# A change to a kernel

A Trainium2 kernel in Tile. Each change is traced through the code before it is run; then its result is given, and at the end why.

## The inputs

From the reference program:

~~~python
D_MODEL = 1024
BATCH = 1
SEQ = 256
DEPTH = 1
ATT_Q_HEADS = 8
ATT_KV_HEADS = 2
ATT_HEAD_DIM = 64
WINDOW = 128
ATT_BLOCK = 128
GLA_HEADS = 4
GLA_DK = 64
GLA_DV = 128
GLA_GATE_RANK = 16
GLA_GATE_NORMALIZER = 16.0
GLA_CHUNK = 64
N_EXPERTS = 32
TOP_K = 4
D_EXPERT = 1024
SWIGLU_LIMIT = 7.0
SWIGLU_ALPHA = 1.702
MOE_BLOCK = 128
NORM_EPS = 1e-6
ATT_WIDTH = ATT_Q_HEADS * ATT_HEAD_DIM
ATT_KV_WIDTH = ATT_KV_HEADS * ATT_HEAD_DIM
GLA_K_WIDTH = GLA_HEADS * GLA_DK
GLA_V_WIDTH = GLA_HEADS * GLA_DV
MIX_WIDTH = ATT_WIDTH + GLA_V_WIDTH
IN_SPLITS = (ATT_WIDTH, ATT_KV_WIDTH, ATT_KV_WIDTH, GLA_K_WIDTH, GLA_K_WIDTH, GLA_V_WIDTH, GLA_V_WIDTH, GLA_GATE_RANK)
IN_WIDTH = 2 * ATT_WIDTH + 2 * ATT_KV_WIDTH + 2 * GLA_K_WIDTH + 2 * GLA_V_WIDTH + GLA_GATE_RANK - ATT_WIDTH
D_FF = 2816
A_HEADS = 8
A_HEAD_DIM = 64
A_WIDTH = A_HEADS * A_HEAD_DIM
MOBA_BLOCK = 256
MOBA_TOPK = 3
Q_CHUNK = 64
G_GROUPS = 8
G_CHUNK = 128
G_WIDTH = 512
G_GROUP_DIM = G_WIDTH // G_GROUPS
def setup_inputs(seed=0):
    out = dict(first_inputs(seed))
    for name, value in second_inputs(seed + 1).items():
        if name != "x":
            out[name + "_2"] = value
    return out
def setup_inputs(seed=0):
    import zlib
    import numpy as np
    out = dict(_drawn_inputs(seed))
    spreads = {}
    factors = {'g_post_mix': 4.626,
     'g_post_ffn': 8.0,
     'g_gla_norm': 2.715,
     'sinks': 4.359,
     'b_router': 3.606,
     'b_mlp1': 7.807,
     'b_mlp2': 8.0,
     'ffn1_norm_2': 2.792,
     'mix_norm_2': 2.812,
     'gmlp_ln_g_2': 8.0,
     'gmlp_ln_b_2': 45.82,
     'gmlp_b_s_2': 3.798,
     'b_gate_2': 8.0,
     'ffn2_norm_2': 3.149}
    for name, (base, spread) in spreads.items():
        noise = np.random.default_rng([zlib.crc32(name.encode()), seed]).standard_normal(out[name].shape)
        drawn = base * np.exp(spread * noise) if base else spread * noise
        out[name] = __import__('jax').numpy.asarray(drawn.astype(out[name].dtype))
    for name, factor in factors.items():
        out[name] = (out[name] * factor).astype(out[name].dtype)
    return out
~~~

## The kernel

This version passes the check below. Parts that the changes do not touch are left out, as marked.

~~~python
from contextlib import ExitStack
import numpy as np
import concourse.bass as bass
import concourse.tile as tile
from concourse import mybir
from concourse.bass import ds
from concourse._compat import with_exitstack
F32 = mybir.dt.float32
F32R = mybir.dt.float32r
BF16 = mybir.dt.bfloat16
I32 = mybir.dt.int32
U32 = mybir.dt.uint32
AF = mybir.ActivationFunctionType
OP = mybir.AluOpType
# ... lines 15 to 17 left out
D = 1024
KD = D // 128
NE = 32
CAP = 64
# ... lines 22 to 27 left out
NA = 4
# ... lines 29 to 40 left out
def body(ctx: ExitStack, tc: tile.TileContext, I, out, dbg=None, n_experts=NE):
# ... lines 42 to 47 left out
    xpool = ctx.enter_context(tc.tile_pool(name="xres", bufs=1))
    ring = ctx.enter_context(tc.tile_pool(name="ring", bufs=1))
    rst = ctx.enter_context(ExitStack())
    mconst = rst.enter_context(tc.tile_pool(name="mconst", bufs=1))
    ringe = rst.enter_context(tc.tile_pool(name="ringe", bufs=1))
    b13 = mconst.tile([128, 2 * D], BF16, name="b13")
    oh3 = mconst.tile([128, NE], BF16, name="oh3")
# ... lines 55 to 61 left out
    FC = S4.enter_context(tc.tile_pool(name="first", bufs=1, side="right"))
    psA = ctx.enter_context(tc.tile_pool(name="psA", bufs=4, space=bass.MemoryType.PSUM))
    SW = ctx.enter_context(ExitStack())
    banks = {"w": SW.enter_context(tc.tile_pool(name="psW", bufs=4, space=bass.MemoryType.PSUM))}
    ctx.enter_context(tc.manual_schedule())
    def acc(name):
        return psA.tile([128, 512], F32, name=name, tag="acc")
    def wps(name):
        if len(banks) == 1:
            return banks["w"].tile([128, 512], F32, name=name, tag="w")
        tags = banks["tags"]
        tags.append(tags.pop(0))
        return banks["w"].tile([128, 512], F32, name=name, tag=tags[-1], bufs=1)
    chunks = []
    state = {"loaded": 0}
    slots = [(ring, f"chunk{i}", 10 ** 9) for i in range(NA)]
# ... lines 78 to 80 left out
    tiles = {}
# ... lines 82 to 131 left out
        for _ in range(n):
# ... lines 133 to 166 left out
    x_tok = xpool.tile([128, 2, D], F32, name="x_tok", tag="xa")
# ... lines 168 to 184 left out
        small.append((t, bass.AP(tensor=src.tensor, offset=src.offset, ap=[[0, 128], [1, n]])))
# ... lines 186 to 211 left out
    nc.gpsimd.affine_select(ident, ones, pat, OP.is_equal, 0.0, base=0, channel_multiplier=-1)
    nc.gpsimd.affine_select(upper, ones, pat, OP.is_ge, 0.0, base=0, channel_multiplier=-1)
# ... lines 214 to 253 left out
    def split(pool, src, shape, name, tag, bufs, hi_view=None):
# ... lines 255 to 259 left out
    def mm3(ps, wl, xl, nk, first=True, k0=0):
        (wh, wo), (xh, xo) = wl, xl
        for k in range(nk):
            for a, b in ((wh(k), xh[:, k0 + k, :]), (wh(k), xo[:, k0 + k, :]), (wo(k), xh[:, k0 + k, :])):
                nc.tensor.matmul(ps, a, b, start=first, stop=False, skip_group_check=True)
                first = False
# ... lines 266 to 271 left out
        for _ in range(3):
# ... lines 273 to 284 left out
        nc.scalar.activation(y, ss, AF.Sqrt, scale=scale, bias=eps_t[:, 0:1])
        nc.vector.tensor_scalar(v, ss, scale, EPS, op0=OP.mult, op1=OP.add)
# ... lines 287 to 295 left out
    class Rstd:
        def __init__(self, pool, ps, y=None):
            self.pool, self.ps, self.y = pool, ps, y
            self.p = self.part = None
        def add(self, c, square):
# ... lines 301 to 303 left out
            nc.tensor.matmul(self.p[32 * g:32 * g + 32, :T], avg, square, start=(c < 4), stop=(c >= 4),
                             tile_position=(0, 32 * g), skip_group_check=True)
# ... lines 306 to 330 left out
    def down3(banks, w, xh, xl, first):
        wh, wl = w
        for c in range(KD):
            o = banks[c // 2][:, (c % 2) * 256:(c % 2) * 256 + 256]
            cs = slice(c * 128, (c + 1) * 128)
# ... lines 336 to 343 left out
        def __init__(self, pool, bufs, ahead, high=0, tag=None):
# ... lines 345 to 404 left out
    class Normed:
# ... lines 406 to 410 left out
        def high(self, c0, c1, x=None):
            for c in range(c0, c1):
                nc.scalar.activation(self.hi[:, c, :], self.x[:, c, :] if x is None else x[:, c - c0, :], AF.Copy,
                                     scale=self.gain(c))
# ... lines 415 to 435 left out
    class Attention:
# ... lines 437 to 439 left out
        def step(self, i):
# ... lines 441 to 467 left out
            for h, b, sl in parts:
                nc.scalar.activation(S[:, h, sl], ps[h][:, sl], AF.Exp, bias=nm[:, b, h:h + 1],
                                     scale=0.125 if self.scale is None else self.scale[:, b:b + 1],
# ... lines 471 to 518 left out
    with ExitStack() as ph:
        P = ph.enter_context(tc.tile_pool(name="pre", bufs=1, side="right"))
# ... lines 521 to 536 left out
        ps = [wps("xp") for _ in range(4)]
# ... lines 538 to 616 left out
        Z = S0.enter_context(tc.tile_pool(name="att", bufs=1, side="right"))
# ... lines 618 to 713 left out
        def gla_scale():
# ... lines 715 to 720 left out
            for n in range(len(work) + 2):
# ... lines 722 to 724 left out
                if 1 <= n <= len(work):
                    _, _, a, b = work[n - 1]
                    nc.scalar.activation(ts[n - 1], a if b is None else ts[n - 1], AF.Exp)
                if n < len(work):
                    _, _, a, b = work[n]
                    ts.append(Z.tile([128, 8, 64], F32, name="gexp", tag="gexp", bufs=2))
# ... lines 731 to 771 left out
        def gla_out():
            o_sb = late["o"] = P.tile([128, 2, 4, 128], F32, name="o_sb", tag="qT")
            for b in range(2):
# ... lines 775 to 786 left out
                nc.scalar.activation(o_sb[:, b], po.rearrange("p (h v) -> p h v", h=4), AF.Copy)
                scr = Z.tile([128, 4, 128], F32, name="scr", tag="gexp", bufs=2)
                nc.scalar.activation(scr, po.rearrange("p (h v) -> p h v", h=4), AF.Square, scale=128.0 ** -0.5)
# ... lines 790 to 798 left out
        def gla_end(h):
# ... lines 800 to 803 left out
            of = Z.tile([128, T], F32, name="of", tag=("ks", "kd", "qs", "bT")[h])
            nc.vector.scalar_tensor_tensor(of, pt[:, :T], 0.5, sgT[:, h, :], op0=OP.mult, op1=OP.mult)
            nc.scalar.activation(mixh[:, 4 + h, :], of, AF.Copy)
            yield
            nc.vector.tensor_tensor(mixl[:, 4 + h, :], of, mixh[:, 4 + h, :].bitcast(F32), op=OP.subtract)
# ... lines 809 to 814 left out
        def gains():
            nc.vector.scalar_tensor_tensor(gs[:, 2, :], modT[:, 32:40], 1.0, vT[:, 16:24], op0=OP.add, op1=OP.mult)
            nc.vector.tensor_tensor(gs[:, 3, :], modT[:, 40:48], vT[:, 24:32], op=OP.mult)
            nc.vector.tensor_tensor(w_rt, w_rt, gs[:, 2, :][:, :, None].to_broadcast([128, KD, NE]), op=OP.mult)
# ... lines 819 to 838 left out
        def modulate_some(n):
            for _ in range(n):
# ... lines 841 to 844 left out
        for u in range(18):
# ... lines 846 to 850 left out
            if u < 4:
                nc.scalar.activation(qT[:, u, :], z, AF.Copy)
            elif u == 4:
                nc.scalar.activation(kT, z, AF.Copy)
            elif u == 5 or 10 <= u < 14:
                tmp = Y.tile([128, T], F32, name="vtmp", tag="vtmp", bufs=2)
                nc.scalar.activation(tmp, z, AF.Copy)
                pipe.start(later(to_tok(tmp, av if u == 5 else gv[:, :, (u - 10) * 128:(u - 9) * 128])))
            elif u < 8:
                nc.scalar.activation(gkT[:, u - 6, :], z, AF.Copy)
            elif u < 10:
                nc.scalar.activation(gqT[:, u - 8, :], z, AF.Copy, scale=0.125)
            else:
                i = u - 14
                nc.scalar.activation(sgT[:, i, :], z, AF.Tanh, scale=0.5)
# ... lines 866 to 869 left out
        S1.close()
        more_slots(rst, "ringb", NB, state["moe_end"])
        Y = rst.enter_context(tc.tile_pool(name="ringc", bufs=1))
# ... lines 873 to 877 left out
        y_ps = [acc("y") for _ in parts]
        def out_k(k, w, n):
            b, h = parts[n]
            t, cs = slice(b * 128, (b + 1) * 128), slice(h * 512, (h + 1) * 512)
            for i, (x, v) in enumerate(((mixh, w[0]), (mixl, w[0]), (mixh, w[1]))):
                nc.tensor.matmul(y_ps[n], x[:, k, t], v[:, cs], start=(k + i == 0), stop=(k + i == 9),
                                 skip_group_check=True)
        for k in range(6):
            if k == 4:
                pipe.drain()
                S0.close()
                more_slots(rst, "ringd", ND, state["moe_end"])
# ... lines 890 to 914 left out
        slots.extend((Y, f"ringc{i}", state["moe_end"]) for i in range(NC))
        load_more()
        for n, (b, h) in enumerate(parts):
            xv = x_tok[:, b, h * 512:(h + 1) * 512]
# ... lines 919 to 922 left out
    S4.close()
# ... lines 924 to 927 left out
    def plan_block():
        def reg(name):
            order[name] = len(U.items)
        def plan_ffn(n, seq):
            for f in range(NF):
                seq.append(("gu", f))
                if f == 2:
                    seq.append(("d", 0))
                if f > 1 and (n == 1 or f < NF - 2):
                    seq.append(("d", f - 1))
# ... lines 938 to 964 left out
    def swiglu(F, n, xn, seq, down, each=None, y=None):
        sp = {}
        gups = {}
        st = Stats(B, acc) if y is None else Rstd(B, acc, y)
        rs = None
        def act(f, halves=((0, 2),)):
            gu = F.tile([128, 2, T], F32, name="gu", tag="gu", bufs=2)
            s = F.tile([128, T], F32, name="fs", tag="fs", bufs=2)
            for a0, a1 in halves:
                p = gups[f][a0][:, a0 * T:a1 * T].rearrange("p (a t) -> p a t", t=T)
                nc.vector.tensor_tensor(gu[:, a0:a1, :], p,
                                        rs[:, None, :].to_broadcast([128, a1 - a0, T]), op=OP.mult)
# ... lines 977 to 984 left out
        for kind, f in seq:
            if kind == "gu":
# ... lines 987 to 1001 left out
                mm3(gups[f][1][:, T:2 * T], pair(U.get(order[("u", n, f)])), xn.pair, KD, first=last)
# ... lines 1003 to 1011 left out
    def ffn1(x, xn, x_out, gain, y):
        dps = []
        def down(f, sp):
            if not dps:
                dps.extend(acc("dn") for _ in range(4))
            down3(dps, U.get(order[("d", 1, f)]), *sp, f == 0)
        with tc.tile_pool(name="ffn1", bufs=1, side="right") as F:
            swiglu(F, 1, xn, seq1, down, y=y)
        out = Normed(B, x_out, gain)
        for b in range(5):
            if b < 4:
                cs = slice(2 * b, 2 * b + 2)
                nc.vector.scalar_tensor_tensor(x_out[:, cs, :], dps[b].rearrange("p (a t) -> p a t", a=2), 0.5,
                                               x[:, cs, :], op0=OP.mult, op1=OP.add)
# ... lines 1026 to 1029 left out
    with ExitStack() as ph:
        P = ph.enter_context(tc.tile_pool(name="moe", bufs=1, side="right"))
        more_slots(rst, "ringf", NF2, state["moe_end"])
        q1 = P.tile([128, 2, NE], F32, name="q1")
        gt2 = P.tile([128, 2, NE, 2], F32, name="gt2")
        for b in range(2):
            nc.gpsimd.tensor_copy(gt2[:, b, :, 0], tokid[:, b:b + 1].to_broadcast([128, NE]))
        nit = P.tile([128, NE], I32, name="nit")
        def select(qsl, n, w=CAP, tag="sel", bufs=2):
            sel = P.tile([128, 2, n, w], F32R, name="sel", tag=tag, bufs=bufs)
            for b in range(2):
                nc.vector.tensor_tensor(sel[:, b, 0:n, :], slot1[:, None, 0:w].to_broadcast([128, n, w]),
                                        qsl(b).to_broadcast([128, n, w]), op=OP.is_equal)
            return sel
        def gather_rows(sel, w):
            ps = []
            for q in range(2):
                p = wps("xrp")
                if q == 0:
                    for b in range(2):
                        nc.tensor.matmul(p[0:w, 0:1], sel[:, b].bitcast(F32), yt[:, b:b + 1], start=(b == 0),
                                         stop=(b == 1), skip_group_check=True)
                    yg = P.tile([128, 1], F32, name="yg", tag="yg", bufs=2)
                    nc.vector.tensor_copy(yg[0:w, :], p[0:w, 0:1])
# ... lines 1054 to 1072 stand in the diff
                for c in range(4):
                    k = 4 * q + c
                    at = p[:, c * w + i * CAP:c * w + (i + 1) * CAP]
                    if c < 2:
                        nc.scalar.activation(xg[:, k, :], at, AF.Identity, scale=gs[:, 2, k:k + 1],
                                             bias=modT[:, 24 + k:25 + k])
                    elif c == 2:
                        v = xg[:, k:k + 2, :]
                        at = p[:, c * w:4 * w].rearrange("p (c s) -> p c s", c=2)[:, :, i * CAP:(i + 1) * CAP]
                        nc.vector.tensor_tensor(v, at, gs[:, 2, k:k + 2][:, :, None].to_broadcast([128, 2, CAP]),
                                                op=OP.mult)
                        nc.vector.tensor_tensor(v, v, modT[:, 24 + k:26 + k][:, :, None].to_broadcast([128, 2, CAP]),
                                                op=OP.add)
        def gather_few(sel, w, xg):
# ... lines 1087 to 1092 left out
            for b in range(2):
                for x in (x_hi, x_lo):
                    for g in range(n):
                        nc.tensor.matmul(p[w * g:w * g + w, 0:m], ys[:, b], x[:, b, g * m:(g + 1) * m].bitcast(F32),
                                         start=(b == 0 and x is x_hi), stop=(b == 1 and x is x_lo),
                                         skip_group_check=True, tile_position=(0, w * g))
            xr = P.tile([128, 512], F32, name="xr", tag="yh", bufs=1)
            nc.scalar.activation(xr[:, 0:m], p[:, 0:m], AF.Copy)
# ... lines 1101 to 1103 left out
            for c in range(m):
                transpose(qs[c // h][:, c % h * 128:(c % h + 1) * 128], xr[:, c * 128:(c + 1) * 128])
            for c in range(m):
                at = qs[c // h][:, c % h * 128:(c % h + 1) * 128].rearrange("p (g s) -> p g s", g=n)
                if c < h:
                    to = xg.rearrange("p (g c) s -> p c g s", c=m)[:, c]
                    for v, t, op in ((at, gs[:, 2, :], OP.mult), (to, modT[:, 24:32], OP.add)):
                        t = t.rearrange("p (g c) -> p c g", c=m)[:, c, :, None].to_broadcast([128, n, w])
                        nc.vector.tensor_tensor(to, v, t, op=op)
                else:
                    for g in range(n):
                        k = m * g + c
                        nc.scalar.activation(xg[:, k, :], at[:, g], AF.Identity, scale=gs[:, 2, k:k + 1],
                                             bias=modT[:, 24 + k:25 + k])
        groups = [list(range(e, min(e + GB, n_experts))) for e in range(0, n_experts, GB)]
        def group_size(gi):
            return len(groups[gi])
        def group_select(gi):
            e0 = groups[gi][0]
            n = group_size(gi)
            return select(lambda b: q1[:, b, e0:e0 + n][:, :, None], n)
        def group_tile(gi):
            return [P.tile([128, KD, CAP], F32, name="xg", tag="xg", bufs=3) for _ in groups[gi]]
        strict = P.tile([128, 128], BF16, name="strict", tag="selx")
        nc.gpsimd.affine_select(strict, ones, pat, OP.is_gt, 0.0, base=0, channel_multiplier=-1)
        ones_b = P.tile([128, 128], BF16, name="ones_b", tag="sg")
# ... lines 1130 to 1135 stand in the diff
                for c in range(4 * h, 4 * h + 4):
                    transpose(pts[c // 2][:, (c % 2) * 256 + b * 128:(c % 2) * 256 + b * 128 + 128],
                              x_tok[:, b, c * 128:(c + 1) * 128])
            nc.scalar.activation(x1[:, 4 * h:4 * h + 2, :], pts[2 * h].rearrange("p (a t) -> p a t", a=2), AF.Copy)
            nc.vector.tensor_copy(x1[:, 4 * h + 2:4 * h + 4, :], pts[2 * h + 1].rearrange("p (a t) -> p a t", a=2))
            if h == 0:
                yt = token_rstd(P, 1)
        for c in range(KD):
            g = c % 4
            nc.tensor.matmul(pl[32 * g:32 * g + 32, :T], w_rt[:, c, :], x1[:, c, :], start=(c < 4), stop=(c >= 4),
                             tile_position=(0, 32 * g), skip_group_check=True)
        lpart = P.tile([128, T], F32, name="lpart", tag="og")
        nc.scalar.activation(lpart, pl[:, :T], AF.Copy)
        pl = wps("pl2")
        for b in range(2):
# ... lines 1151 to 1164 stand in the diff
                                           op0=OP.mult, op1=OP.add)
        v8 = P.tile([128, 2, 8], F32, name="v8")
        i8 = P.tile([128, 2, 8], U32, name="i8", tag="yh")
        if8 = P.tile([128, 2, 8], F32, name="if8", tag="yl")
        for b in range(2):
            nc.vector.max(v8[:, b, :], rt[:, b, :])
# ... lines 1171 to 1175 left out
        for b in range(2):
            nc.vector.tensor_tensor(oh[:, b], iota_e[:, None, :].to_broadcast([128, 4, NE]),
                                    if8[:, b, 0:4][:, :, None].to_broadcast([128, 4, NE]), op=OP.is_equal)
# ... lines 1179 to 1182 left out
        nc.tensor.matmul(pp[:, 0:32], strict, M[:, 0, :], start=True, stop=False, skip_group_check=True)
        nc.tensor.matmul(pp[:, 32:64], ones_b, M[:, 0, :], start=False, stop=False, skip_group_check=True)
        nc.tensor.matmul(pp[:, 32:64], strict, M[:, 1, :], start=False, stop=False, skip_group_check=True)
        nc.tensor.matmul(pp[:, 64:96], ones_b, M[:, 0, :], start=False, stop=False, skip_group_check=True)
        nc.tensor.matmul(pp[:, 64:96], ones_b, M[:, 1, :], start=False, stop=True, skip_group_check=True)
        nc.vector.scalar_tensor_tensor(q1, pp[:, 0:64].rearrange("p (b e) -> p b e", b=2), 1.0, M,
# ... lines 1189 to 1206 stand in the diff
        nc.scalar.activation(ex, ex, AF.Exp)
        og = P.tile([128, 2, 4, NE], F32, name="og", tag="og")
        nc.vector.tensor_reduce(es[:, 0, :], ex, axis=AX.X, op=OP.add)
        nc.vector.reciprocal(es[:, 1, :], es[:, 0, :])
        nc.vector.tensor_tensor(ex, ex, es[:, 1, :][:, :, None].to_broadcast([128, 2, 4]), op=OP.mult)
# ... lines 1212 to 1225 stand in the diff
            return o_ps[2 * b + h][:, c:c + m]
        def slots_of(e, sel, w, pm):
            for b in range(2):
                for c in range(128 // w):
                    nc.tensor.matmul(pm[w * c:w * c + w, 0:2], sel[:, b, :].bitcast(F32), gt2[:, b, e, :],
                                     start=(b == 0), stop=(b == 1), skip_group_check=True, tile_position=(0, w * c))
# ... lines 1232 to 1244 stand in the diff
                uv = u.rearrange("p (f s) -> p f s", s=2)
                g = P.tile([128, 256], F32, name="g", tag="g", bufs=1)
                s = P.tile([128, 256], F32, name="s", tag="s", bufs=1)
                a = a_sb[:, r, :]
                nc.vector.tensor_scalar(g, uv[:, :, 0], 7.0, None, op0=OP.min)
                nc.scalar.activation(s, g, AF.Sigmoid, scale=1.702)
                nc.vector.tensor_scalar(a, uv[:, :, 1], -7.0, 7.0, op0=OP.max, op1=OP.min)
                nc.vector.tensor_tensor(g, g, s, op=OP.mult)
                nc.vector.scalar_tensor_tensor(a, a, 1.0, g, op0=OP.add, op1=OP.mult)
        def turn(a_sb, rs, aT, pt):
            for r in rs:
                for h in range(2):
                    transpose(pt[:, (2 * r + h) * 128:(2 * r + h + 1) * 128], a_sb[:, r, h * 128:(h + 1) * 128])
                nc.scalar.activation(aT[:, r * 256:(r + 1) * 256], pt[:, r * 256:(r + 1) * 256], AF.Copy)
        def down_q(yp, w, wt, q, aT, part=None):
# ... lines 1260 to 1262 left out
            for h in range(2):
                a = aT[:, (2 * r + h) * 128 + c * w:(2 * r + h) * 128 + (c + 1) * w]
                for d in range(n):
# ... lines 1266 to 1270 left out
                    nc.tensor.matmul(yp[w * d:w * d + w, 0:m], a, wt[:, o:o + m],
                                     start=(q + h == 0), stop=(q + h == 4), skip_group_check=True,
                                     tile_position=(0, w * d))
        def rows_out(yp, w, tg):
            m = w * D // 128
            yh = P.tile([128, m], F32R, name="yh", tag="yh", bufs=1)
            yl = P.tile([128, m], F32R, name="yl", tag="yl", bufs=1)
            nc.scalar.activation(yh, yp[:, 0:m], AF.Copy, scale=tg[:, 1:2])
            nc.vector.scalar_tensor_tensor(yl, yp[:, 0:m], tg[:, 1:2], yh.bitcast(F32), op0=OP.mult, op1=OP.subtract)
            return yh, yl
        def between():
            for p in o_ps:
                nc.vector.tensor_copy(seen, p[:, 0:1])
        def spread(rows, w, sg):
            n = 128 // w
            for g in range(n // 2):
                if g:
                    between()
                for y in rows:
                    for b in range(2):
                        for dh in (g, g + n // 2):
                            p = slice(w * dh, w * dh + w)
                            nc.tensor.matmul(o_part(b, dh, n), sg[p, b * 128:(b + 1) * 128], y[p, :], start=False,
                                             stop=False, skip_group_check=True, tile_position=(w * dh, 0))
        seen = P.tile([128, 1], F32, name="seen")
        NX = (T - CAP) // MORE
# ... lines 1297 to 1306 left out
        def further(e, ax):
            def load(key, n):
                wt = P.tile([128, 512], F32, name="wx", tag="yl" if n % 2 else "aT", bufs=1)
# ... lines 1310 to 1317 left out
            us = [wps("v")]
            up_start(us, MORE, e)
            for k in range(KD):
                for u, i, c in blocks(us, MORE):
                    nc.tensor.matmul(u, xgx[:, k, :], load(("m1", e, k), i), start=False, stop=(k == KD - 1),
                                     skip_group_check=True, tile_position=(0, c))
            glu(us, ax)
# ... lines 1325 to 1338 left out
                            further(e, ax)
        ng = len(groups)
        ahead = late = None
        for e in range(n_experts):
            gi, j = divmod(e, GB)
            look = e == groups[gi][-1] and gi + 1 < ng
# ... lines 1345 to 1357 stand in the diff
            if late is not None:
                spread(*late)
            up(0, (3,))
            up(1, (3,))
            if e == n_experts - 1:
                gs3 = [P.tile([128, 512], F32, name="gs3", tag="xg", bufs=3) for _ in range(2)]
                for _ in gain_row(gs3, 3):
                    pass
            more = nc.values_load(nit[0:1, e:e + 1], min_val=0, max_val=NX)
            def up_more(ks, e=e):
                vs = [wps("v")]
                if 0 in ks:
                    up_start(vs, MORE, e)
                for k in ks:
                    for u, n, c in blocks(vs, MORE):
                        nc.tensor.matmul(u, xgx[:, k, :], raw(("m1", e, k))[:, n * 512:(n + 1) * 512], start=(k == 4),
                                         stop=(k % 4 == 3), skip_group_check=True, tile_position=(0, c))
                return vs[0]
            vx = P.tile([128, 512], F32, name="vx", tag="aT", bufs=1)
            with tc.If(more > 0):
                next_slots(e, q1, CAP)
                nc.scalar.activation(vx, up_more(range(4)), AF.Copy)
            for k in range(4):
# ... lines 1381 to 1387 stand in the diff
                for k in range(4, KD):
                    up(0, (k,))
                    up(1, (k,))
                x_tok = xpool.tile([128, 2, D], F32, name="x_tok", tag="xa")
                for b in range(2):
                    nc.gpsimd.tensor_tensor(x_tok[:, b, :], x_hi[:, b, :].bitcast(F32), x_lo[:, b, :].bitcast(F32),
                                            op=OP.add)
            else:
                up(0, (4, 5))
                if look:
                    gather_half(xrs, 0, w, nxg)
                up(0, (6, 7))
                if look:
                    gather_half(xrs, 1, w, nxg)
                up(1, range(4, KD))
            if e == min(BIAS_AT, n_experts - 1):
                gd = P.tile([128, 2, 4, NE], F32, name="gd", tag="g", bufs=1)
                gT = P.tile([128, T], F32, name="gT", tag="s", bufs=1)
                nc.vector.tensor_copy(gd, gt2[:, :, None, :, 1].to_broadcast([128, 2, 4, NE]))
# ... lines 1407 to 1409 left out
                nc.scalar.activation(gT, pt[:, :T], AF.Copy)
                dump("gT", gT[0:32, :])
                for g in range(2):
                    if g:
                        between()
                    for b in range(2):
                        for q in (g, g + 2):
                            r = slice(32 * q, 32 * q + 32)
                            nc.tensor.matmul(o_part(b, q, 4), gT[r, b * 128:(b + 1) * 128], b2[r, :], start=False,
                                             stop=False, skip_group_check=True, tile_position=(32 * q, 0))
# ... lines 1420 to 1426 stand in the diff
                glu([vx], ax)
            aT = P.tile([128, 512], F32, name="aT", tag="aT", bufs=1)
            for k in range(4, KD):
# ... lines 1430 to 1435 stand in the diff
            yp = wps("yp")
            down_q(yp, CAP, raw(("m2", e, 0)), 0, aT)
            turn(a_sb, (1,), aT, pt)
            for q in range(1, 4):
                down_q(yp, CAP, raw(("m2", e, q)), q, aT)
            tags, banks["tags"] = banks["tags"], ["u0", "u1"]
# ... lines 1442 to 1450 left out
            banks["tags"] = tags
            for q in range(4):
                done(("m2", e, q))
            late = rows_out(yp, CAP, tg), CAP, sg
            if e == groups[gi][-1]:
                cur = ahead
        MW.close()
        del banks["tags"]
        banks["w"] = ctx.enter_context(tc.tile_pool(name="psV", bufs=4, space=bass.MemoryType.PSUM))
        rst.close()
        B = ctx.enter_context(tc.tile_pool(name="blk2", bufs=1))
# ... lines 1462 to 1466 left out
        E = ph.enter_context(tc.tile_pool(name="moe_end", bufs=1, side="right"))
# ... lines 1468 to 1473 left out
        for b, h in parts:
            cs = slice(h * 512, (h + 1) * 512)
            squares(0, o_ps[2 * b + h], b, h)
            nc.vector.tensor_tensor(u[:, b, cs], o_ps[2 * b + h], gs3[h], op=OP.mult)
        r = token_rstd(E, 0)
        load_table(AF.Sigmoid)
        x2 = xpool.tile([128, KD, T], F32, name="x2", tag="xb")
        xn = Normed(B, x2, vcol("ffn1_norm_2"))
        for h in range(2):
            for b in range(2):
                xv = x_tok[:, b, h * 512:(h + 1) * 512]
                nc.vector.scalar_tensor_tensor(xv, u[:, b, h * 512:(h + 1) * 512], r[:, b:b + 1], xv, op0=OP.mult,
                                               op1=OP.add)
        pts = [acc("x2t").rearrange("p (a t) -> p a t", a=2) for _ in range(4)]
        for h in range(2):
            for b in range(2):
                for c in range(4 * h, 4 * h + 4):
                    transpose(pts[c // 2][:, c % 2, b * 128:(b + 1) * 128], x_tok[:, b, c * 128:(c + 1) * 128])
# ... lines 1492 to 1495 left out
        for b, h in parts:
            squares(1, x_tok[:, b, h * 512:(h + 1) * 512], b, h)
# ... lines 1498 to 1501 left out
        for q in range(4):
# ... lines 1503 to 1505 left out
            else:
                nc.scalar.activation(x, pts[q], AF.Copy)
        dump("x2T", x2)
    x3 = xpool.tile([128, KD, T], F32, name="x3", tag="xa")
# ... lines 1510 to 1512 left out
    with ExitStack() as mx:
        Q = mx.enter_context(tc.tile_pool(name="mix2", bufs=1, side="right"))
# ... lines 1515 to 1521 left out
        m2 = mx.enter_context(ExitStack())
        W = m2.enter_context(tc.tile_pool(name="mix2a", bufs=1, side="right"))
# ... lines 1524 to 1526 left out
        m3 = m2.enter_context(ExitStack())
        W3 = m3.enter_context(tc.tile_pool(name="mix2b", bufs=1, side="right"))
        lng = W3.tile([128, 512], F32, name="lng")
        lnb = W3.tile([128, 512], F32, name="lnb")
        for t, s in ((lng, I["gmlp_ln_g_2"]), (lnb, I["gmlp_ln_b_2"])):
            nc.gpsimd.dma_start(t, bass.AP(tensor=s.tensor, offset=s.offset, ap=[[0, 128], [1, 512]]))
# ... lines 1533 to 1538 left out
        def turned(src, dst, scale=None):
            for a in range(2):
                pt = acc("tt2")
# ... lines 1542 to 1545 left out
                if scale is None:
                    nc.scalar.activation(d, pt[:, :256].rearrange("p (b c) -> p b c", b=2), AF.Copy)
                else:
                    for b in range(2):
                        nc.scalar.activation(d[:, b, :], pt[:, b * 128:(b + 1) * 128], AF.Copy, scale=scale[:, b:b + 1])
        def gelu2(ps, rs, dst, j):
            z = W3.tile([128, 2, T], F32, name="z", tag="z", bufs=2)
            t = W3.tile([128, 2, T], F32, name="ge", tag="ge", bufs=2)
            nc.vector.tensor_tensor(z, ps, rs[:, None, :].to_broadcast([128, 2, T]), op=OP.mult)
# ... lines 1555 to 1557 left out
            nc.scalar.activation(t, t, AF.Tanh, scale=0.7978845608028654 * 0.044715)
# ... lines 1559 to 1564 left out
        def values2(ps, dst):
            d = W3.tile([128, 2, T], F32, name="vt2", tag="vt2", bufs=1)
            nc.scalar.activation(d, ps, AF.Copy)
            yield
            yield from turned(d, dst, st.r.y)
        def spatial_weights(ws, wT):
            for q in range(2):
                pt = acc("wst")
                for g in range(4):
                    transpose(pt[:, g * 128:(g + 1) * 128], ws[:, q * 4 + g, :])
                nc.scalar.activation(wT[:, q * 4:q * 4 + 4, :], pt.rearrange("p (g i) -> p g i", g=4), AF.Copy)
                yield
            nc.gpsimd.affine_select(wT, wT, [[0, 8], [1, 128]], OP.is_ge, 0.0, base=0, channel_multiplier=-1)
        def layer_norm():
# ... lines 1579 to 1587 left out
            for b in range(2):
                yield
                nc.vector.tensor_scalar(vg[:, b, :], vg[:, b, :], mv[:, b, 0:1], rsd[:, b:b + 1], op0=OP.subtract,
# ... lines 1591 to 1594 left out
        def spatial(i):
            pm = acc("mx")
            for s in range(2):
                nc.tensor.matmul(pm[64 * s:64 * s + 64, :T], ident[0:32, 2 * i + s:2 * i + s + 1].to_broadcast([32, 64]),
                                 bs[:, None, :].to_broadcast([32, 2, 128]), start=True, stop=False,
# ... lines 1600 to 1608 left out
            nc.scalar.activation(gmh[:, i, :], t, AF.Copy)
            yield
            nc.vector.tensor_tensor(gml[:, i, :], t, gmh[:, i, :].bitcast(F32), op=OP.subtract)
        st = Stats(B, acc)
        rs = None
        held = []
        for n, j in enumerate(IN2):
            ps = wps("z2")
            for a in range(2):
                mm3(ps[:, a * T:(a + 1) * T], pair(U.get(order[("in2", j, a)])), xn.pair, KD, first=(a == 0))
# ... lines 1619 to 1632 left out
            held.append((j, ps.rearrange("p (a t) -> p a t", a=2)))
            while rs is not None and held:
                k, z = held.pop(0)
                i = 2 * (k % 2)
                if k < 2:
                    nc.scalar.activation(q2[:, i:i + 2, :], z, AF.Copy)
                elif k < 4:
                    nc.vector.tensor_tensor(k2[:, i:i + 2, :], z, rs[:, None, :].to_broadcast([128, 2, T]), op=OP.mult)
# ... lines 1641 to 1648 left out
        A = Attention(W3, acc, q2, lambda i: k2[:, i, :], lambda i, s, b: v2[:, b, 128 * i + 64 * s:128 * i + 64 * s + 64],
                      mask2_b, y8, None, ath, atl)
        for j in range(8):
            ps = wps("gt")
            for a in range(2):
                mm3(ps[:, a * T:(a + 1) * T], pair(U.get(order[("gate", j, a)])), xn.pair, KD, first=(a == 0))
# ... lines 1655 to 1661 left out
            nc.vector.tensor_tensor(g, ps.rearrange("p (a t) -> p a t", a=2), rs[:, None, :].to_broadcast([128, 2, T]),
                                    op=OP.mult)
            for a in range(2):
                nc.scalar.activation(g[:, a, :], g[:, a, :], AF.Tanh, scale=0.5, bias=hb[:, 2 * j + a:2 * j + a + 1])
# ... lines 1666 to 1668 left out
        m3.close()
        m2.close()
        W = mx.enter_context(tc.tile_pool(name="mix2d", bufs=1, side="right"))
        mgh = W.tile([128, KD, T], F32R, name="mgh")
        mgl = W.tile([128, KD, T], F32R, name="mgl")
        def merged(c, ps):
# ... lines 1675 to 1678 left out
            nc.scalar.activation(mgh[:, c, :], g[:, 0, :], AF.Copy)
            yield
            nc.vector.tensor_tensor(mgl[:, c, :], g[:, 0, :], mgh[:, c, :].bitcast(F32), op=OP.subtract)
        for j in range(2):
            for a in range(2):
                ua, ug = (U.get(order[(s, j, a)]) for s in ("ba", "bg"))
                for o in range(2):
                    ps = wps("br")
                    mm3(ps[:, 0:T], pair(ua, 256, o * 128), (ath, atl), 4)
                    mm3(ps[:, T:2 * T], pair(ug, 256, o * 128), (gmh, gml), 4, first=False)
# ... lines 1689 to 1691 left out
        x4 = xpool.tile([128, KD, T], F32, name="x4", tag="xb")
# ... lines 1693 to 1704 left out
    x5 = xpool.tile([128, 2, D], F32, name="x5", tag="xa")
    parts = ((0, 0), (0, 1), (1, 0), (1, 1))
    dps, fg, held = [], [], []
    def part(n):
        b, h = parts[n]
        return b, h, slice(h * 512, (h + 1) * 512)
    def turn_x4(f):
        if f == 0:
            t = B.tile([128, D], F32, name="fgain", tag="sq", bufs=1)
            g = I["final_norm_2"]
            nc.gpsimd.dma_start(t, bass.AP(tensor=g.tensor, offset=g.offset, ap=[[0, 128], [1, D]]))
            fg.append(t)
        elif f < 5:
            b, h, cs = part(f - 1)
# ... lines 1719 to 1721 left out
            nc.scalar.activation(x5[:, b, cs], pt, AF.Copy)
        elif f == NF - 1:
            load_table(AF.Sqrt)
    def down_part(n, f, w, sp):
        b, h, cs = part(n)
# ... lines 1727 to 1739 left out
    F = ctx.enter_context(tc.tile_pool(name="ffn2", bufs=1, side="right"))
    swiglu(F, 2, xn, seq2, down2, turn_x4)
    o_tok = F.tile([128, 2, D], F32, name="o_tok")
    def sums(n):
        b, h, cs = part(n)
# ... lines 1745 to 1748 left out
    def gained(n):
        b, _, cs = part(n)
# ... lines 1751 to 1755 left out
    def scaled(n, r):
        b, h, cs = part(n)
# ... lines 1758 to 1798 left out
~~~

## The check

Each version is built for the chip and then run in the instruction-level simulator with its race detector on. The run must end, and the outputs must be finite and agree with the reference within bounds. A version can fail by a data race, a semaphore race, a deadlock, NaN or inf, wrong values, a read of memory that it has not written, or a refusal by the build. The simulator fills memory that was never written with NaN and refuses most reads of bytes that still belong to an earlier tile. Tile gives a tile its slot at its first write; tiles of one tag take their slots in the order in which the code first writes them, while other ready work may be reordered; a deadlock over slots is found when the kernel is built.

## Change 1, to the kernel above

~~~diff
--- before.py
+++ after.py
@@ -1054,19 +1054,22 @@
                     ps.append(yg)
                     first = p
                 else:
-                    for n, pn in ((1, p), (0, first)):
-                        for b in range(2):
-                            for x in (x_hi, x_lo):
+                    for n, pn in ((0, p), (1, first)):
+                        for x in (x_hi, x_lo):
+                            for b in range(2):
                                 nc.tensor.matmul(pn[0:w, :], sel[:, b], x[:, b, n * 512:(n + 1) * 512],
                                                  start=(b == 0 and x is x_hi), stop=(b == 1 and x is x_lo),
                                                  skip_group_check=True)
                     ps += [p, first]
             return ps
+        def gather_out(ps, w):
+            xr = []
+            for q in range(2):
+                xr.append(P.tile([128, 512], F32, name="xr", tag="yl" if q else "yh", bufs=1))
+                nc.scalar.activation(xr[q][0:w, :], ps[1 + q][0:w, :], AF.Copy, scale=ps[0][0:w, :])
+            return ps[1:], xr
         def gather_half(ps, q, w, xgs):
-            yg, p = ps[0], ps[1 + q]
-            q = 1 - q
-            xr = P.tile([128, 512], F32, name="xr", tag="yh", bufs=1)
-            nc.scalar.activation(xr[0:w, :], p[0:w, :], AF.Copy, scale=yg[0:w, :])
+            p, xr = ps[0][q], ps[1][q]
             for c in range(4):
                 nc.tensor.transpose(p[:, c * w:(c + 1) * w], xr[0:w, c * 128:(c + 1) * 128], ident[0:w, 0:w])
             for i, xg in enumerate(xgs):
@@ -1130,6 +1133,10 @@
         nc.gpsimd.memset(ones_b, 1.0)
         x1 = xpool.tile([128, KD, T], F32, name="x1", tag="xb")
         pts = [acc("ht") for _ in range(4)]
+        SW.close()
+        MW = ph.enter_context(ExitStack())
+        banks["w"] = MW.enter_context(tc.tile_pool(name="psM", bufs=1, space=bass.MemoryType.PSUM))
+        banks["tags"] = ["w0", "w1"]
         pl = wps("pl")
         for h in range(2):
             for b in range(2):
@@ -1151,14 +1158,27 @@
             nc.tensor.matmul(pl[:, b * 32:(b + 1) * 32], lpart[:, b * 128:(b + 1) * 128], fold, start=(b == 0),
                              stop=(b == 1), skip_group_check=True)
         dump("x1T", x1)
+        o_ps = [acc("moe_o") for _ in range(4)]
+        for p in o_ps:
+            nc.tensor.matmul(p, oh3[96:128, 0:1].to_broadcast([32, 128]), b13[96:128, 0:512], start=True, stop=False,
+                             skip_group_check=True, tile_position=(96, 0))
+        def blocks(us, w):
+            n = 128 // w
+            return [(us[i // n][w * (i % n):w * (i % n) + w, :], i, w * (i % n)) for i in range(4)]
+        def up_start(us, w, e):
+            for u, i, c in blocks(us, w):
+                nc.tensor.matmul(u, oh3[:, e:e + 1].to_broadcast([128, w]), b13[:, i * 512:(i + 1) * 512], start=True,
+                                 stop=False, skip_group_check=True, tile_position=(0, c))
+        def up_banks():
+            return [banks["w"].tile([128, 512], F32, name=f"u{i}", tag=f"u{i}") for i in range(2)]
+        us0 = up_banks()
+        up_start(us0, CAP, 0)
         x_hi = xpool.tile([128, 2, D], F32R, name="x_hi", tag="xb")
         x_lo = P.tile([128, 2, D], F32R, name="x_lo")
-        for h in (1, 0):
+        for h in range(2):
             for b in range(2):
                 cs = slice(h * 512, (h + 1) * 512)
                 nc.scalar.activation(x_hi[:, b, cs], x_tok[:, b, cs], AF.Copy)
-                nc.gpsimd.tensor_tensor(x_lo[:, b, cs], x_tok[:, b, cs], x_hi[:, b, cs].bitcast(F32), op=OP.subtract)
-        slots.append((xpool, "xa", state["moe_end"] - 14))
         rt = P.tile([128, 2, NE], F32, name="rt", tag="aT")
         for b in range(2):
             nc.vector.scalar_tensor_tensor(rt[:, b, :], pl[:, b * 32:(b + 1) * 32], yt[:, b:b + 1], lbias,
@@ -1189,18 +1209,23 @@
                                        op0=OP.add, op1=OP.mult)
         sel0 = group_select(0)
         nc.vector.tensor_scalar(nit, pp[:, 64:96], float(MORE - 1 - CAP), None, op0=OP.add)
+        for h in range(2):
+            for b in range(2):
+                cs = slice(h * 512, (h + 1) * 512)
+                nc.vector.tensor_tensor(x_lo[:, b, cs], x_tok[:, b, cs], x_hi[:, b, cs].bitcast(F32), op=OP.subtract)
+        slots.append((xpool, "xa", state["moe_end"] - 14))
+        xg0 = group_tile(0)
+        w = group_size(0) * CAP
+        xrs = gather_out(gather_rows(sel0, w), w)
+        for h in range(2):
+            gather_half(xrs, h, w, xg0)
+        cur = sel0, xg0
         nc.vector.tensor_scalar(nit, nit, MORE.bit_length() - 1, None, op0=OP.arith_shift_right)
         nc.vector.tensor_scalar(nit, nit, 0.0, None, op0=OP.max)
         nmax = P.tile([128, 1], I32, name="nmax")
         nc.vector.tensor_reduce(nmax, nit, axis=AX.X, op=OP.max)
         q3 = P.tile([128, 2, NE], F32, name="q3")
         nc.vector.tensor_scalar(q3, q1, -float(CAP), None, op0=OP.add)
-        xg0 = group_tile(0)
-        w = group_size(0) * CAP
-        xrs = gather_rows(sel0, w)
-        for h in range(2):
-            gather_half(xrs, h, w, xg0)
-        cur = sel0, xg0
         ex = P.tile([128, 2, 4], F32, name="ex")
         es = P.tile([128, 2, 2], F32, name="esum")
         nc.vector.tensor_tensor(ex, v8[:, :, 0:4], v8[:, :, 0:1].to_broadcast([128, 2, 4]), op=OP.subtract)
@@ -1212,14 +1237,6 @@
         for b in range(2):
             nc.vector.tensor_tensor(og[:, b], oh[:, b], ex[:, b, :][:, :, None].to_broadcast([128, 4, NE]), op=OP.mult)
             nc.vector.tensor_reduce(gt2[:, b, :, 1], og[:, b].rearrange("p k e -> p e k"), axis=AX.X, op=OP.add)
-        SW.close()
-        MW = ph.enter_context(ExitStack())
-        banks["w"] = MW.enter_context(tc.tile_pool(name="psM", bufs=1, space=bass.MemoryType.PSUM))
-        banks["tags"] = ["w0", "w1"]
-        o_ps = [acc("moe_o") for _ in range(4)]
-        for p in o_ps:
-            nc.tensor.matmul(p, oh3[96:128, 0:1].to_broadcast([32, 128]), b13[96:128, 0:512], start=True, stop=False,
-                             skip_group_check=True, tile_position=(96, 0))
         def o_part(b, dh, n):
             m = D // n
             h, c = divmod(dh * m, 512)
@@ -1232,13 +1249,6 @@
         def slot_rows(pm, tg, sg):
             nc.vector.tensor_copy(tg, pm[:, 0:2])
             nc.vector.tensor_scalar(sg, iota_t, pm[:, 0:1], None, op0=OP.is_equal)
-        def blocks(us, w):
-            n = 128 // w
-            return [(us[i // n][w * (i % n):w * (i % n) + w, :], i, w * (i % n)) for i in range(4)]
-        def up_start(us, w, e):
-            for u, i, c in blocks(us, w):
-                nc.tensor.matmul(u, oh3[:, e:e + 1].to_broadcast([128, w]), b13[:, i * 512:(i + 1) * 512], start=True,
-                                 stop=False, skip_group_check=True, tile_position=(0, c))
         def glu(us, a_sb, rs=(0,)):
             for r in rs:
                 u = us[r]
@@ -1345,13 +1355,14 @@
             sel, xg = cur
             if look:
                 nsel = group_select(gi + 1)
-            us = [banks["w"].tile([128, 512], F32, name=f"u{i}", tag=f"u{i}") for i in range(2)]
+            us = up_banks() if e else us0
             def up(i, ks, us=us, xg=xg, e=e, j=j):
                 for k in ks:
                     for u, n, c in blocks(us, CAP)[2 * i:2 * i + 2]:
                         nc.tensor.matmul(u, xg[j][:, k, :], raw(("m1", e, k))[:, n * 512:(n + 1) * 512],
                                          start=False, stop=(k == KD - 1), skip_group_check=True, tile_position=(0, c))
-            up_start(us, CAP, e)
+            if e:
+                up_start(us, CAP, e)
             for k in range(3):
                 up(0, (k,))
                 up(1, (k,))
@@ -1381,7 +1392,7 @@
                 done(("m1", e, k))
             if look:
                 w = group_size(gi + 1) * CAP
-                xrs = gather_rows(nsel, w)
+                xrs = gather_out(gather_rows(nsel, w), w)
                 nxg = group_tile(gi + 1)
                 ahead = nsel, nxg
             if e == n_experts - 1:
@@ -1420,7 +1431,7 @@
             a_sb = P.tile([128, 2, 256], F32, name="a_sb", tag="yl", bufs=1)
             tg = P.tile([128, 2], F32, name="tg", tag="tg", bufs=1)
             sg = P.tile([128, T], F32R, name="sg", tag="sg", bufs=1)
-            glu(us, a_sb, (0, 1))
+            glu(us, a_sb)
             ax = P.tile([128, 1, 256], F32, name="ax", tag="sely", bufs=1)
             with tc.If(more > 0):
                 nc.vector.tensor_tensor(vx, vx, up_more(range(4, KD)), op=OP.add)
@@ -1430,6 +1441,7 @@
                 done(("m1", e, k))
             pt = wps("apt")
             turn(a_sb, (0,), aT, pt)
+            glu(us, a_sb, (1,))
             pm = banks["w"].tile([128, 512], F32, name="pm", tag="u0")
             slots_of(e, sel[:, :, j], CAP, pm)
             slot_rows(pm, tg, sg)
~~~

### Trace

1. The hunks in order.
   - `gather_rows`: half 0 goes to `p`, half 1 to `first`; the `x` and `b` loops swap.
   - `gather_out` is new and makes two `xr` tiles, tags `yh` and `yl`. `gather_half` now takes `p` and `xr` from it.
   - `psW` closes and `psM` opens before `pl`, with tags `w0`, `w1` and later `u0`, `u1`.
   - `o_ps`, its opening matmuls, `blocks`, `up_start`, `up_banks` and `us0` move before the `x_hi` copies.
   - `x_lo` moves from GpSimd to VectorE, after the first `nit` write. The `xa` slot append and the first gather move too.
   - The loop uses `us0` at `e == 0` and skips `up_start` there; its gather goes through `gather_out`.
   - `glu` is split: r=0 before the `If`, r=1 after `turn(a_sb, (0,), aT, pt)`.

2. Do the halves still match? Old list: `[yg, p(half 1), first(half 0)]`, with `q = 1 - q`, so q=0 meant half 1. New list: `[yg, p(half 0), first(half 1)]`. `gather_out` returns `ps[1:], xr`, so q=0 gives `p` with half 0 and k = 0..3; q=1 gives `first` with half 1 and k = 4..7. `gs[:, 2, k:k + 1]` and `modT[:, 24 + k:25 + k]` follow k. The halves agree.

3. Flags of the swapped loops: the order is (hi,0), (hi,1), (lo,0), (lo,1). `start=(b == 0 and x is x_hi)` is true only first, `stop` only last. `first` also held the `yg` column; `tensor_copy(yg[0:w, :], p[0:w, 0:1])` is emitted before its start=True matmul, so the read precedes the overwrite as a tracked dependency. The sum is complete on both banks.

4. Are `xr` values intact when the transposes overwrite the bank? The ACT copy reads `ps[1 + q][0:w, :]` and the transpose writes `p[:, c * w:(c + 1) * w]` later in the code. That is a write after read on the same tile, which gets a wait. Both copies now precede both halves, and each has its own SBUF tile, so the q=1 copy cannot erase xr[0].

5. PSUM capacity: `psA` has 4 banks, and `psM` has w0, w1, u0, u1 at one each. The total is 8 of 8. `psW` is closed before `psM` opens, and no printed line after `SW.close()` uses a tile from it: `pl` is now made after.

6. Rotation of w0/w1 with only two banks. `wps` rotates and takes the last tag: `pl` w0, `pl2` w1. `pl` is read into `lpart` before any third tile. `pp` is created in a left-out line; if by `wps`, it gets w0. The gather takes w1 (needs `pl2` read: `rt` does so earlier) and w0 (needs `pp` read). The `pp` readers are `q1` and `nc.vector.tensor_scalar(nit, pp[:, 64:96], ...)`, both before the gather. A `wps` hidden in `token_rstd` would only shift the parity: `pl2` and `pp` still alternate and both are read before the gather. No cycle here.

7. Acc banks: `pts` holds four, then `o_ps` wants four. The last `pts` readers are the copies into `x1`, emitted in the h=1 trip, before the `o_ps` matmuls. From there until the end of the MoE no acc bank is free. Does anything printed in the newly covered stretch call `acc`? `rt`, `v8`, `oh`, the select and the gather do not; the gather uses `wps`. Whether `pp` uses `acc` stands in a left-out line, so it cannot be settled; its siblings `pl` and `pl2` use `wps`.

8. `us0`: `up_start(us0, CAP, 0)` gives four matmuls. `blocks(us, 64)` yields us[0][0:64], us[0][64:128], us[1][0:64], us[1][64:128] at columns 0 and 64. Each start=True clears only its own two quadrants, so the pair in one bank does not disturb each other. Between this and the first `up`, does anything clear those bits? The PSUM page of the Trainium skill says a `first_mm` clears only its own bank on the quadrants written. The matmuls between target w0 and w1. At e=0, `start=False` therefore adds to the bias as before. At e=1 `up_banks()` runs and `if e:` calls `up_start`. At e=31 the same.

9. Tag u0: `us0[0]`, then `pm` at e=0. `us[0]` is last read in glu r=0, before `pm`'s first write in `slots_of`. `us[1]` is read by glu r=1, also before `pm` and before `banks["tags"]` becomes `["u0", "u1"]`. No tile of u0/u1 is made while one is still to be read.

10. Who writes `oh3` and `b13` before the earlier use? Both come from `mconst`, opened at the start; the writing lines are left out. The printed moved-over stretch contains no write to either. Tile orders the matmuls behind writes traced before them. Rows 96:128 feed `o_ps` exactly as before.

11. Different row tiles in one bank: `o_ps` is written at (96, 0), after full-height transposes into the same banks. The ACT and VectorE reads into `x1` lie between them, so the second write waits for a reader that waited for the first. The next writes to `o_ps` come in the loop, after a full gather on PE; nothing printed brings them nearer than before. The `us0` writes go to other banks and use full rows.

12. `x_lo` on VectorE: inputs `x_tok` and `x_hi.bitcast(F32)` both start at partition 0, so the two-quadrant hazard does not arise. The output is a separate tile in SBUF. The subtraction and the F32R output dtype are unchanged. Its writes precede `gather_rows(sel0, w)`, the first reader. `x_hi` takes `xb` after the router matmuls have read `x1`.

13. Can a ring load take `xa` while `x_tok` is still needed? `slots.append((xpool, "xa", ...))` now stands after all eight `x_hi`/`x_lo` instructions, which are the last reads of the old `x_tok`. The new `x_tok` comes at e=31, as before. The slot is safe.

14. Tags `yh` and `yl` before the loop: `i8` and `if8` own them. `if8` is last read when `oh` is made, before `pp` is even accumulated. `i8` has no printed reader after that. So xr[0] and xr[1] can enter. Sizes: xr is 512 × 4 = 2048 bytes, `a_sb` 2 × 256 × 4 = 2048, so neither tag grows.

15. The same tags in a look trip: `late` holds `yh` and `yl` from e-1. `spread(*late)` runs before `up(0, (3,))`, and `gather_out` comes after it, so both are free. The xr tiles are read by `gather_half(xrs, 0, ...)` and `(xrs, 1, ...)`, both before `a_sb` takes `yl` in glu and before `rows_out` takes `yh`. The last trip has `look` false. Is a `wx` tile (`yl`) made in between? `further` is called from lines in part left out, but the printed gather span has none.

16. w0/w1 in a look trip: the gather holds one until `gather_half(xrs, 0, ...)` and the other until `gather_half(xrs, 1, ...)`. The first `up_more` is before the gather, the second after glu r=0, and `pt` later still. The span between holds only `up` on us, so no third w tile is wanted.

17. The split glu: `g` and `s` (bufs=1) serve r=0, then `glu([vx], ax)` inside the `If`, then r=1; each use ends before the next starts. `a_sb[:, 0, :]` is written before `turn(..., (0,), ...)`, and `a_sb[:, 1, :]` before `turn(a_sb, (1,), ...)`, which stands after `down_q(..., 0, aT)`. `yl` gets no other tile in between: `ax` is `sely`, `aT` is `aT`. At the bias trip `gd` and `gT` are consumed before glu r=0. Rounding is the same.

18. `nit`: its add comes before the gather, the shift and max after, and `values_load` is in the loop. The order of operations on it is unchanged. `gt2` is still filled before `slots_of`.

19. Weighing: no printed step gives a fault. The riskiest new access is the first gather on two rotating banks with `o_ps` holding all acc banks; it is closed by the `nit` read of `pp` standing before `gather_rows`. The second is the `yl` tile of `gather_out`, closed by `spread(*late)` before it and glu after it. What remains is the left-out maker of `pp`, where an `acc` would deadlock. The forecast is that the version passes.

Verdict before the run: it passes the check (chance of passing: 87 in 100).

### Result

The version passed the check.

## Why change 1 passed

A near version deadlocked:

~~~text
DeadlockException: Deadlock detected!
Tile xrp_1870 (needed by I-1871, InstMatmult from kernel.py::1060) is waiting for a slot of tag 'w0' of pool 'psM' (bufs=1); all of that tag's slots are held by pp_1849.
If the tiles on a line above must be live at the same time, raise bufs= for their tag or give some of them another tag.
  line 1807, in kernel: with tile.TileContext(nc) as tc:
~~~

From that version to this one:

~~~diff
--- before.py
+++ after.py
@@ -1209,4 +1209,5 @@
                                        op0=OP.add, op1=OP.mult)
         sel0 = group_select(0)
+        nc.vector.tensor_scalar(nit, pp[:, 64:96], float(MORE - 1 - CAP), None, op0=OP.add)
         for h in range(2):
             for b in range(2):
@@ -1220,5 +1221,4 @@
             gather_half(xrs, h, w, xg0)
         cur = sel0, xg0
-        nc.vector.tensor_scalar(nit, pp[:, 64:96], float(MORE - 1 - CAP), None, op0=OP.add)
         nc.vector.tensor_scalar(nit, nit, MORE.bit_length() - 1, None, op0=OP.arith_shift_right)
         nc.vector.tensor_scalar(nit, nit, 0.0, None, op0=OP.max)
~~~

The tightest place is the first gather, because `psM` opens earlier and leaves `wps` two one-bank tags. By the rotation, `pl` takes w0 and `pl2` takes w1. The message puts `pp` in w0. `gather_rows` then asks for w1 and w0, and the matmuls into its second tile need the bank of `pp` to be released.

With each engine's order fixed by `tc.manual_schedule()`, a VectorE reader of `pp` that stands in the code behind the VectorE work of `gather_half` waits for that work, which needs the gather's matmuls; so the VectorE readers of `pp` must come before it. The two printed readers are the one that makes `q1` and `nc.vector.tensor_scalar(nit, pp[:, 64:96], float(MORE - 1 - CAP), None, op0=OP.add)`, and both do.

The near version had that `nit` line after `cur = sel0, xg0`. Its message says `xrp_1870` waits for tag 'w0' of `psM`, all held by `pp_1849`. The `nit` read was the only line that moved, so it kept `pp` alive past the gather that needed its bank. The later shift and max on `nit` read only SBUF, so they may stay behind the gather.

The deciding rule comes from the message and the code: a tile whose tag has `bufs=1` gets its slot only after the holder's last reader, tiles of a tag follow code order, and under `tc.manual_schedule()` each engine issues its instructions in code order, so a last reader that stands on its engine behind work waiting for the new tile never runs. The near version gave no program, so it has no behaviour on a chip. This version was not run on a chip.

The trace in hindsight. The forecast was right. Step 6 decided it: it gave `pp` tag w0, sent the gather to w1 then w0, and named the `nit` read as one that must precede the gather; step 19 ranked this as the riskiest access. Recounted, the rotation, the eight PSUM banks of step 5, the 2048 bytes of step 14 and the eight instructions of step 13 all hold. 

Steps 6 and 7 rested on the left-out line that makes `pp`; the message settles it, since `pp_1849` sits in `psM` under w0. Step 10 rested on the left-out lines that write `oh3` and `b13`, and step 15 on partly hidden calls of `further`; the pass shows no fault there in the simulator.

To carry over. When a change moves a gather or a pool switch so that `wps` rotates over two one-bank tags, list every reader of the tile now holding each tag and check that all of them stand in the code before the first write of the next tile of that tag.
